# A change to a kernel

A Trainium2 kernel in raw Bass. Each change is traced through the code before it is run; then its result is given, and at the end why.

## The inputs

From the reference program:

~~~python
D_MODEL = 1024
BATCH = 1
SEQ = 256
DEPTH = 2
HEAD_DIM = 64
NSA_HEADS = 8
NSA_KV_HEADS = 2
NSA_GROUP = NSA_HEADS // NSA_KV_HEADS
NSA_WIDTH = NSA_HEADS * HEAD_DIM
KV_WIDTH = NSA_KV_HEADS * HEAD_DIM
CMP_LEN = 32
CMP_STRIDE = 16
CMP_HIDDEN = 2 * HEAD_DIM
SEL_BLOCK = 64
N_SELECT = 16
WINDOW = 512
Q_BLOCK = 128
MASK_VALUE = -1e30
SEL_FORCE = 1e6
CONV_WIDTH = 256
CONV_K = 3
HGRN_HEADS = 4
HGRN_WIDTH = HGRN_HEADS * HEAD_DIM
HGRN_CHUNK = 64
LB_FLOOR = 1e-30
MIX_WIDTH = NSA_WIDTH + CONV_WIDTH + HGRN_WIDTH
ROPE_THETA = 10000.0
MEM_LEN = 256
CROSS_HEADS = 4
CROSS_WIDTH = CROSS_HEADS * HEAD_DIM
N_GROUPS = 4
EXPERTS_PER_GROUP = 8
N_EXPERTS = N_GROUPS * EXPERTS_PER_GROUP
EXPERT_TOP_K = 2
D_EXPERT = 512
RMS_EPS = 1e-6
IN_SIZES = (NSA_WIDTH, KV_WIDTH, KV_WIDTH, KV_WIDTH, KV_WIDTH, KV_WIDTH, KV_WIDTH, NSA_HEADS * 3,
            CONV_WIDTH, CONV_WIDTH, CONV_WIDTH, HGRN_WIDTH, HGRN_WIDTH, HGRN_WIDTH, HGRN_WIDTH)
IN_WIDTH = sum(IN_SIZES)
def setup_inputs(seed: int = 0) -> dict:
    key = jax.random.key(seed)
    ks = jax.random.split(key, 24)
    f32 = jnp.float32
    def nrm(k, shape, scale):
        return jax.random.normal(k, shape, f32) * scale
    def gain(k, shape):
        return 1.0 + 0.1 * jax.random.normal(k, shape, f32)
    D = D_MODEL
    return {
        'x': nrm(ks[0], (BATCH, SEQ, D), 1.0),
        'mem': nrm(ks[1], (BATCH, MEM_LEN, D), 1.0),
        'w_in': nrm(ks[2], (DEPTH, D, IN_WIDTH), D ** -0.5),
        'conv_w': nrm(ks[3], (DEPTH, CONV_K, CONV_WIDTH), CONV_K ** -0.5),
        'cmp_pe': nrm(ks[4], (DEPTH, 2, CMP_LEN, HEAD_DIM), 0.02),
        'cmp_w1': nrm(ks[5], (DEPTH, 2, CMP_LEN * HEAD_DIM, CMP_HIDDEN), (CMP_LEN * HEAD_DIM) ** -0.5),
        'cmp_w2': nrm(ks[6], (DEPTH, 2, CMP_HIDDEN, HEAD_DIM), CMP_HIDDEN ** -0.5),
        'hgrn_lb_logits': nrm(ks[7], (DEPTH, HGRN_WIDTH), 1.0),
        'hgrn_norm': gain(ks[8], (DEPTH, HGRN_WIDTH)),
        'w_out': nrm(ks[9], (DEPTH, MIX_WIDTH, D), MIX_WIDTH ** -0.5),
        'cross_wq': nrm(ks[10], (DEPTH, D, CROSS_WIDTH), D ** -0.5),
        'cross_wkv': nrm(ks[11], (DEPTH, D, 2 * CROSS_WIDTH), D ** -0.5),
        'cross_wo': nrm(ks[12], (DEPTH, CROSS_WIDTH, D), CROSS_WIDTH ** -0.5),
        'router_group_w': nrm(ks[13], (DEPTH, D, N_GROUPS), D ** -0.5),
        'router_group_b': nrm(ks[14], (DEPTH, N_GROUPS), 0.01),
        'router_expert_w': nrm(ks[15], (DEPTH, D, N_EXPERTS), D ** -0.5),
        'router_expert_b': nrm(ks[16], (DEPTH, N_EXPERTS), 0.01),
        'expert_w_gate_up': nrm(ks[17], (DEPTH, N_EXPERTS, D, 2 * D_EXPERT), D ** -0.5),
        'expert_w_down': nrm(ks[18], (DEPTH, N_EXPERTS, D_EXPERT, D), D_EXPERT ** -0.5),
        'norm_mix': gain(ks[19], (DEPTH, D)),
        'norm_cross': gain(ks[20], (DEPTH, D)),
        'norm_mem': gain(ks[21], (DEPTH, D)),
        'norm_ffn': gain(ks[22], (DEPTH, D)),
        'norm_final': gain(ks[23], (D,)),
    }
def setup_inputs(seed=0):
    import zlib
    import numpy as np
    out = dict(_drawn_inputs(seed))
    spreads = {}
    factors = {'cmp_pe': 2.998, 'router_group_b': 4.522}
    for name, (base, spread) in spreads.items():
        noise = np.random.default_rng([zlib.crc32(name.encode()), seed]).standard_normal(out[name].shape)
        drawn = base * np.exp(spread * noise) if base else spread * noise
        out[name] = jnp.asarray(drawn.astype(out[name].dtype))
    for name, factor in factors.items():
        out[name] = (out[name] * factor).astype(out[name].dtype)
    return out
~~~

## The kernel

This version passes the check below. Parts that the changes do not touch are left out, as marked.

~~~python
from contextlib import ExitStack
import concourse.bass as bass
from concourse import mybir
F32 = mybir.dt.float32
BF16 = mybir.dt.bfloat16
U8 = mybir.dt.uint8
I32 = mybir.dt.int32
ALU = mybir.AluOpType
ACT = mybir.ActivationFunctionType
AX = mybir.AxisListType.X
P = 128
D = 1024
EPS = 1e-6
LB_FLOOR = 1e-30
HD = 64
KV = 2
GRP = 4
NCMP = 16
TOP_IDX = 1000.0
SLOTS = 32
BLOCKS = 3
ROWS = BLOCKS * SLOTS
# ... lines 23 to 25 left out
GROUPS = [(br, tt, i, n) for tt, heads in enumerate((((0, 4),), ((0, 2), (2, 2)))) for br in ("sel", "win")
          for i, n in heads]
NN = len(GROUPS)
GROUPS += [("cross", tt, 0, 2) for tt in range(2)]
# ... lines 30 to 43 stand in the diff
PLACE = {name: (b, n) for b, names in USES.items() for n, name in enumerate(names)}
DVE_STEPS, POOL_STEPS = 162, 23
N_UNITS = 12
W2_AT = 8 * (C_CB - C_KW)
UNIT_COLS = [2048, 4096, 4096, 4096, 4096, W2_AT + 128, 4096, 4096, 2048, 4096, 4096, 4096]
LAST_USE = ["memk", "hq", "ksvs", "q1", "cmph", "cmpo", "cc", "hi", "hg", "wo2", "wo3", "co3"]
# ... lines 50 to 56 left out
def hymba(nc, L, x, mem, w_units, w_gu, w_dn, norm_final,
          params, lb_logits, consts, masks, out):
    T = 256
    DEPTH = L
    E = w_gu.shape[1]
    PAIRS = E // 2
# ... lines 63 to 65 left out
    with ctx:
        def sb(name, shape, dt=F32):
            return ctx.enter_context(nc.sbuf_tensor(name, shape, dt))
        def sem(name):
            return ctx.enter_context(nc.semaphore(name))
        banks = [ctx.enter_context(nc.psum_tensor(f"bank{b}", [P, 512], F32)) for b in range(8)]
        h = sb("h", [P, 2, 1024])
        memT = sb("memT", [P, 8, 256])
# ... lines 74 to 80 stand in the diff
        lbf = sb("lbf", [P, DEPTH, 2])
        oml = sb("oml", [P, DEPTH, 2])
        small = sb("small", [P, 254])
        posv = sb("posv", [P, 2, PAIRS, BLOCKS])
        gates = sb("gates", [P, 2, PAIRS, BLOCKS])
        order_i = sb("order_i", [1, E], I32)
        npass_i = sb("npass_i", [1, 2], I32)
        dense = sb("dense", [P, 3, 4096])
        ring = sb("ring", [P, 3, 4096])
        share = sb("share", [P, 12288])
        rest = sb("rest", [P, 4352])
        ident = cst[:, 0:128]
        perm = cst[:, 128:256]
        tri = cst[:, 256:384]
        ones = cst[:, 384:512]
# ... lines 96 to 100 left out
        cmp_ok = cst[:, 1092:1124].rearrange("p (t c) -> p t c", t=2)
        own_block = cst[:, 1124:1132].rearrange("p (i v) -> p i v", v=2)
        block_step = cst[:, 1132:1132 + BLOCKS]
# ... lines 104 to 109 stand in the diff
        def cut(t, sizes):
            at, views = 0, []
            for n in sizes:
# ... lines 113 to 155 left out
        cmp_hv = sb("cmp_hv", [P, GRP, KV * NCMP])
        kc = sb("kc", [P, NCMP])
        gate = sb("gate", [P, 2, 24])
        cvw = sb("cvw", [P, 6])
        (ssq, rs, hsum, hrs, lbt, cmx, csum, crr) = cut(small[:, 0:92], [2, 2, 8, 8, 24, 16, 16, 16])
# ... lines 161 to 164 left out
        (xg_b, ys_b, sgate, hid, ht_b, pm_b, pg_b, pgt_b) = cut(
            rest[:, :], [8 * ROWS, 1024, 768, 768, 384, 2 * ROWS, 2 * ROWS, 256])
        xg = xg_b.rearrange("p (k s) -> p k s", k=8)
        pm = pm_b.rearrange("p (t e s) -> p t e s", t=2, e=BLOCKS)
        pg = pg_b.rearrange("p (t e s) -> p t e s", t=2, e=BLOCKS)
        pgT = pgt_b[0:ROWS, :]
        ys = ys_b[0:ROWS, :]
# ... lines 172 to 179 stand in the diff
        r_top, r_np = ys_b[:, 558:559], ys_b[:, 559:560]
        r_pos = rtile(560, 32)
        r_gate = rtile(624, 32)
# ... lines 183 to 203 left out
        def ev(name):
            of = name[0:2] if name in LEVELS_Q or name in LEVELS_K else name
            if of not in events:
                events[of] = sem(of)
            return events[of]
# ... lines 209 to 214 left out
        s_setup = sem("inputs_loaded")
# ... lines 216 to 221 left out
        pg_of = [sem(f"gated_onehot_ready_{l}") for l in range(DEPTH)]
# ... lines 223 to 234 left out
        def alone(eng):
            eng.nop(nofuse=True)
# ... lines 237 to 240 left out
        def bank_done(ins, use):
            ins.then_inc(filled[PLACE[use][0]], 1)
# ... lines 243 to 246 left out
        def bank_drained(ins, use):
            ins.then_inc(drained[PLACE[use][0]], 1)
# ... lines 249 to 268 left out
        @block.sync
        def _(sp):
            sp.dma_start(mem_raw, mem.rearrange("(t p) d -> p t d", p=P)).then_inc(s_mem, 16)
# ... lines 272 to 278 stand in the diff
                eloaded, odd_loaded = eloaded_of[l], odd_loaded_of[l]
                def load_unit(u):
                    s = u % 3
# ... lines 282 to 288 left out
                def load_expert(pair, s, odd):
                    e = sp.value_load(order_i[0:1, bass.ds(pair * 2 + s % 2, 1)], min_val=0, max_val=E - 1)
# ... lines 291 to 310 left out
                sp.wait_ge(ev("npass_ready"), l + 1)
# ... lines 312 to 320 left out
                def other_rows(t, odd, it):
                    sp.wait_ge(efilled[2], it)
                    alone(sp)
                    load_expert(t % PAIRS, 3, odd)
                def down(t, odd, it):
                    sp.wait_ge(efilled[4], it * 2 - 1)
                    alone(sp)
                    load_expert(t % PAIRS, 5, odd)
                    sp.wait_ge(efilled[5], it * 2 - 1)
                    alone(sp)
                    load_expert(t % PAIRS, 4, odd)
                for t in range(1, 1 + STEPS_AHEAD):
# ... lines 333 to 335 left out
                    sp.wait_ge(efilled[3], t)
# ... lines 337 to 341 left out
                with sp.Fori(STEPS_AHEAD // 2, npass * (PAIRS // 2) - 1) as i:
                    for step in (1, 2):
# ... lines 344 to 347 left out
                        sp.wait_ge(efilled[3], t)
# ... lines 349 to 354 left out
                sp.wait_ge(efilled[3], it + 1)
# ... lines 356 to 359 left out
            sp.dma_start(out.rearrange("(t p) d -> p t d", p=P), xhat[:, :, :]).then_inc(s_out, 16)
            sp.wait_ge(s_out, 16)
        @block.tensor
        def _(pe):
            def mm(out_ap, lhsT, rhs, start, stop):
                return pe.matmul(out_ap, lhsT=lhsT, rhs=rhs, start=start, stop=stop, skip_group_check=True)
# ... lines 366 to 374 left out
            for l in range(DEPTH):
                efilled, edrained = efilled_of[l], edrained_of[l]
                half_read, small_read = half_read_of[l], small_read_of[l]
                onehot_ready, pg_ready = onehot_of[l], pg_of[l]
                def wait(name):
                    pe.wait_ge(ev(name), nth(name, l))
# ... lines 381 to 383 left out
                def project_T(out_ap, lhsT_of, src, rhs_cols=slice(0, 256)):
                    for k in range(8):
                        ins = mm(out_ap, lhsT_of(k), src[:, k, rhs_cols], k == 0, k == 7)
                    return ins
                def project_N(out_ap, unit, c0, c1, src, tt):
                    for k in range(8):
                        ins = mm(out_ap, src[:, k, tt * P:(tt + 1) * P], unit[:, k, c0:c1], k == 0, k == 7)
                    return ins
                def two_T(use, unit, c0, src):
# ... lines 393 to 396 left out
                    bank_done(ins, use)
                def two_N(use, unit, c0, c1, src):
                    bk = bank_free(pe, l, use)
                    n = c1 - c0
# ... lines 401 to 413 stand in the diff
                        pe.wait_ge(edrained_of[l - 1][b], n_pairs + 2)
                    for b in (2, 3):
# ... lines 416 to 419 left out
                turn("x", "mix", 0)
                turn("x", "mix", 1)
# ... lines 422 to 539 left out
                def turn_probs(n):
                    pe.wait_ge(ev("p_scaled"), l * NG + (n + 1))
# ... lines 542 to 547 left out
                def values(n):
                    wait_drained(pe, l, f"t{n}_0")
                    wait_drained(pe, l, f"t{n}_1")
# ... lines 551 to 705 left out
                bank_done(memory_values(1), "memv")
                settled("cq0")
                scores(NN)
                turn("y", "cross", 1)
                cross_query(1)
                turn_probs(NN)
                settled("cq1", "memv")
                scores(NN + 1)
                bank_free(pe, l, "xo0")
                values(NN)
                cross_out(0)
# ... lines 717 to 738 stand in the diff
                def gather(n, b):
                    if b == 0:
                        pe.wait_ge(onehot_ready, n + 1)
                    pe.wait_ge(edrained[b], n + 1)
                    for d in range(4 * b, 4 * b + 4):
                        for tt in range(2):
                            ins = mm(banks[d // 4][:, (d % 4) * ROWS:(d % 4 + 1) * ROWS], xhat[:, tt, d * P:(d + 1) * P],
# ... lines 746 to 751 stand in the diff
                alone(pe)
                npass = pe.value_load(npass_i[0:1, 0:1], min_val=1, max_val=MAXP)
                def pair(t, odd, slot_of):
                    it = t
                    for b in range(2):
                        pe.wait_ge(edrained[b], t + 2)
                        pe.wait_ge(edrained[2 + b], it * 2 + 1)
                    for half in range(2):
                        for e in range(2):
                            expert_loaded(pe, l, t, odd, half * 2 + e)
                        for k in range(4 * half, 4 * half + 4):
                            for n in range(2):
                                for e in range(2):
                                    at = (2 * n + e) * SLOTS
                                    w = slot_of(half * 2 + e)[:, (k % 4) * 1024 + n * 512:(k % 4) * 1024 + (n + 1) * 512]
                                    ins = mm(banks[2][at:at + SLOTS, 0:512], xg[:, k, e * SLOTS:(e + 1) * SLOTS], w,
                                             k == 0, k == 7)
                        ins.then_inc(small_read if half == 0 else efilled[2], 1)
# ... lines 770 to 774 left out
                        ins.then_inc(half_read if half == 0 else efilled[3], 1)
                    gather(t + 1, 0)
                    pe.wait_ge(pg_ready, it + 1)
                    pe.wait_ge(edrained[7], it * 2 + 1)
# ... lines 779 to 782 left out
                    ins.then_inc(efilled[7], 1)
                    pe.wait_ge(edrained[2], it * 2 + 3)
                    pe.wait_ge(edrained[6], it * 2 + 1)
# ... lines 786 to 788 left out
                    pe.wait_ge(edrained[3], it * 2 + 3)
# ... lines 790 to 792 left out
                    ins.then_inc(efilled[6], 1)
                    gather(t + 1, 1)
                    pe.wait_ge(edrained[6], it * 2 + 2)
                    for b in (4, 5):
                        pe.wait_ge(edrained[b], it * 3 + 1)
# ... lines 798 to 806 left out
                    ins.then_inc(efilled[4], 1)
# ... lines 808 to 813 left out
                    ins.then_inc(efilled[5], 1)
                    pe.wait_ge(edrained[7], it * 2 + 2)
                    for n in range(2):
                        pe.wait_ge(edrained[4 + n], it * 3 + 3)
                    for tt in range(2):
                        for n in range(2):
                            b = (6 if tt == 0 else 4) + n
                            mm(banks[b][:, 0:512], pgT[:, tt * P:(tt + 1) * P], ys[:, n * 512:(n + 1) * 512],
                               True, True).then_inc(efilled[b], 1)
# ... lines 823 to 827 left out
        def _(act):
# ... lines 829 to 835 left out
            act.wait_ge(s_setup, 16 * N_SETUP)
# ... lines 837 to 839 left out
            for l in range(DEPTH):
                efilled, edrained = efilled_of[l], edrained_of[l]
                def wait(name):
                    act.wait_ge(ev(name), nth(name, l))
                def drain(use, pairs):
                    bk = bank_full(act, l, use)
                    for out_ap, part, scale in pairs:
                        ins = copy(out_ap, part(bk), scale)
                    return ins
                def squares(stage, tt):
                    return act.activation(xhat[:, tt, :], h[:, tt, :], ACT.Square, accum_out=ssq[:, tt:tt + 1])
                def scale(stage):
                    act.activation(xhat[:, 0, :], h[:, 0, :], ACT.Identity,
                                   scale=rs[:, 0:1]).then_inc(ev("xhat0_" + stage), 1)
# ... lines 854 to 860 stand in the diff
                    bk = bank_full(act, l, f"{prefix}T{2 * tt + 1}")
                    alone(act)
                    for d in range(4):
                        ins = act.activation(xnT[:, 4 + d, tt * P:(tt + 1) * P], bk[:, d * P:(d + 1) * P],
                                             ACT.Identity, scale=pcol(l, gain + 4 + d, 1))
                    bank_drained(ins, f"{prefix}T{2 * tt + 1}")
                def whole(bk):
                    return bk[:, 0:512]
                act.activation(scratch[:, 33:34], ident[:, 0:1], ACT.Exp)
# ... lines 870 to 875 left out
                bank_drained(drain("memk", [(flat(memk), whole, 1.0)]), "memk")
# ... lines 877 to 881 left out
                bank_drained(act.activation(f_b, whole(bk), ACT.Exp, scale=-1.0), "hf")
                bank_drained(drain("hq", [(q_b, whole, HD ** -0.5)]), "hq")
                bank_drained(drain("ksvs", [(kraw[:, 0, :], lambda b: b[:, 0:256], 1.0),
                                            (vv[:, 0:256], lambda b: b[:, 256:512], 1.0)]), "ksvs")
                bank_drained(drain("q0", [(qraw_b[:, 0:512], whole, 1.0)]), "q0")
                bank_drained(drain("q1", [(qraw_b[:, 512:1024], whole, 1.0)]), "q1")
                bk = bank_full(act, l, "cmph")
                act.activation(cmp_e, bk[:, 0:P], ACT.Exp, scale=-1.0).then_inc(ev("cmp_e"), 1)
# ... lines 890 to 894 left out
                bank_drained(ins, "hidT")
                bank_drained(drain("kw", [(kraw[:, 1, :], lambda b: b[:, 0:256], 1.0)]), "kw")
# ... lines 897 to 899 left out
                bank_drained(act.activation(gate[:, :, :], b3[:, :, P:152], ACT.Exp, scale=-1.0), "vwgl")
                def exps(n):
                    nh = GROUPS[n][3]
                    nk = 512 // nh
                    act.wait_ge(ev("max_ready"), l * NG + (n + 1))
                    for v in range(2):
# ... lines 906 to 912 left out
                        bank_drained(ins, f"s{n}_{v}")
                def keep_pT(n):
                    bank_drained(drain(f"t{n}_0", [(pT_of(n)[:, 0:512], whole, 1.0)]), f"t{n}_0")
                wait("cmp_shifted")
                act.activation(cmpP, cmpP, ACT.Exp,
                               scale=HD ** -0.5).then_inc(ev("cmp_exp"), 1)
                exps(0)
                bank_drained(drain("cb", [(cvb_b, whole, 1.0)]), "cb")
                bank_drained(drain("cmp_t", [(cmpPT, lambda b: b[:, 0:256], 1.0)]), "cmp_t")
                exps(1)
                keep_pT(0)
                bank_drained(drain("cc", [(cvc_b, whole, 1.0)]), "cc")
# ... lines 925 to 928 left out
                bank_drained(copy(hgr_b, whole(bk)), "hg")
                wait("o_tile0")
                copy(mixT[:, 0:2, 0:P], two(banks[6][:, 0:512])[:, :, 0:P]).then_inc(ev("mix0_heads01"), 1)
                exps(3)
                keep_pT(2)
                bank_drained(drain("ch", [(cvh_b, whole, 1.0)]), "ch")
                exps(4)
                keep_pT(3)
                for half in range(2):
                    use = f"off_{half}"
                    ao = A_[2].rearrange("p (c h) t -> p c h t", h=2)[:, :, half, :]
                    bank_drained(drain(use, [(ao, lambda b: two(b[:, 0:256]), 1.0)]), use)
                bank_drained(drain("hi", [(hi_b, whole, 1.0)]), "hi")
# ... lines 942 to 946 left out
                bank_drained(drain("o6", [(mixT[:, 0:2, P:256], lambda b: two(b[:, 0:512])[:, :, P:256], 1.0)]), "o6")
                bk = bank_full(act, l, "hot")
                for c in range(2):
                    ins = act.activation(mixT[:, 6 + c, :], bk[:, c * 256:(c + 1) * 256], ACT.Identity,
                                         scale=pcol(l, HNORM + c, 1))
                bank_drained(ins, "hot")
                def keep_queries(tt):
                    bank_drained(drain(f"cq{tt}", [(cq[:, :, tt * P:(tt + 1) * P], lambda b: two(b[:, 0:256]), 1.0)]),
# ... lines 955 to 957 left out
                turned("y", G_CROSS, 0)
                keep_queries(0)
                bank_drained(drain("memv", [(flat(memv), whole, 1.0)]), "memv")
                turned("y", G_CROSS, 1)
                exps(NN)
                keep_queries(1)
                keep_pT(NN)
                exps(NN + 1)
# ... lines 966 to 974 stand in the diff
                alone(act)
                npass = act.value_load(npass_i[0:1, 0:1], min_val=1, max_val=MAXP)
                with act.Fori(0, npass * PAIRS) as t:
                    it = t
                    act.wait_ge(efilled[2], it + 1)
                    act.activation(sgate[UP, 0:512], banks[2][0:HD, 0:512], ACT.Silu).then_inc(edrained[2], 1)
                    act.wait_ge(efilled[3], it + 1)
                    act.activation(sgate[UP, 512:768], banks[3][0:HD, 0:256], ACT.Silu).then_inc(edrained[3], 1)
                    act.wait_ge(efilled[6], it * 2 + 1)
                    act.activation(ht_b, banks[6][:, 0:384], ACT.Copy).then_inc(edrained[6], 1)
                    act.wait_ge(efilled[4], it * 2 + 1)
                    act.activation(ys[0:HD, 0:512], banks[4][0:HD, 0:512], ACT.Copy).then_inc(edrained[4], 1)
                    act.wait_ge(efilled[5], it * 2 + 1)
# ... lines 988 to 990 left out
                    ins.then_inc(edrained[5], 1)
# ... lines 992 to 997 left out
            act.activation(xhat[:, 0, :], h[:, 0, :], ACT.Identity, scale=rs[:, 0:1]).then_inc(ev("xhat0_final"), 1)
        @block.gpsimd
        def _(pool):
# ... lines 1001 to 1006 left out
            pool.wait_ge(s_setup, 16 * N_SETUP)
# ... lines 1008 to 1011 left out
            for l in range(DEPTH):
                chain = Chain(pool, pool_step, l * POOL_STEPS, POOL_STEPS, apart=True)
                def wait(name):
                    pool.wait_ge(ev(name), nth(name, l))
                    alone(pool)
# ... lines 1017 to 1019 left out
                pool.tensor_copy(cvw[:, :], pcol(l, CONVW, 6)).then_inc(ev("conv_w"), 1)
# ... lines 1021 to 1043 left out
                for L in HALVES[1:] + [128]:
# ... lines 1045 to 1055 left out
                    if L == 4:
                        wait_drained(pool, l, "q0")
                        wait_drained(pool, l, "q1")
                        tt_(qrot, qraw, cos.unsqueeze(1).broadcast_to([P, GRP, 256]), ALU.mult).then_inc(ev("q_cos"), 1)
                    if L == 8:
                        wait_drained(pool, l, "ksvs")
                        wait_drained(pool, l, "kw")
                        tt_(krot, kraw, cos.unsqueeze(1).broadcast_to([P, 2, 256]), ALU.mult).then_inc(ev("k_cos"), 1)
# ... lines 1064 to 1074 left out
                                                 cvw[:, c * 3 + tap:c * 3 + tap + 1], None, ALU.mult)
                    chain.link(ins)
                    chain.link(tt_(cvy_b, cvy_b, cvh_b, ALU.add))
# ... lines 1078 to 1084 stand in the diff
            V = dve
            MUL, ADD, SUB, MAX, MIN, EQ, GT, LT = (ALU.mult, ALU.add, ALU.subtract, ALU.max, ALU.min, ALU.is_equal,
                                                   ALU.is_gt, ALU.is_lt)
            setup = Chain(dve, setup_step, 0, None)
            def bc(ap, *shape):
                return ap.broadcast_to([P, *shape])
            def inverse_root(link, y, squares, scale):
                n = y.shape[1]
                x, t = root_x[:, 0:n], root_t[:, 0:n]
                link(V.tensor_scalar(x, squares, scale, EPS, MUL, ADD))
                link(V.tensor_scalar(t.bitcast(I32), x.bitcast(I32), 1, None, ALU.logical_shift_right))
                link(V.tensor_scalar(y.bitcast(I32), t.bitcast(I32), -1.0, float(0x5F3759DF), MUL, ADD))
                for step in range(3):
                    link(V.tensor_tensor(t, y, y, MUL))
                    link(V.scalar_tensor_tensor(t, t, -0.5, x, MUL, MUL))
                    ins = V.scalar_tensor_tensor(y, t, 1.5, y, ADD, MUL)
# ... lines 1101 to 1105 left out
            setup.link(inverse_root(setup.link, rs, ssq, 1.0 / D))
            for tt in range(2):
                V.tensor_scalar(mem_raw[:, tt, :], mem_raw[:, tt, :], rs[:, tt:tt + 1], None,
                                MUL).then_inc(ev("mem_hat"), 1)
# ... lines 1110 to 1116 stand in the diff
            dve.wait_ge(ev("lb_exp"), 1)
            setup.link(V.tensor_reduce(tot_, oml[:, :, :].rearrange("p l c -> p c l"), AX, ADD))
            setup.link(V.reciprocal(tot_, tot_))
            setup.link(V.tensor_tensor(oml[:, :, :], oml[:, :, :], bc(tot_.unsqueeze(1), DEPTH, 2), MUL))
            setup.link(V.tensor_copy(lbf[:, 0, :], oml[:, 0, :]))
            for j in range(1, DEPTH):
                setup.link(V.tensor_tensor(lbf[:, j, :], lbf[:, j - 1, :], oml[:, j, :], ADD))
            setup.link(V.tensor_copy(run, oml[:, 0, :]))
            setup.link(V.tensor_tensor(lbf[:, :, :], lbf[:, :, :], bc(run.unsqueeze(1), DEPTH, 2), SUB))
            setup.link(V.tensor_scalar(oml[:, :, :], lbf[:, :, :], -1.0, 1.0, MUL, ADD))
            setup.link(V.tensor_scalar(lbf[:, :, :], lbf[:, :, :], LB_FLOOR, None, MAX))
            dve.wait_ge(ev("mem_turned"), 1)
            for j in range(4):
                g = bc(pcol(0, G_MEM + 2 * j, 2).unsqueeze(2), 2, 256)
                ins = V.tensor_tensor(xnT[:, 2 * j:2 * j + 2, :], two(banks[j][:, 0:512]), g, MUL)
            ins.then_inc(ev("memG"), 1)
            for j in range(4):
                V.tensor_copy(flat(memT[:, 2 * j:2 * j + 2, :]), banks[j][:, 0:512]).then_inc(drained[j], 1)
            for j in range(4):
                dve.wait_ge(drained[j], 1)
            dve.wait_ge(ev("masks"), 2)
            V.memset(scratch[:, 24:25], 0.0).then_inc(ev("memT_ready"), 1)
            for l in range(DEPTH):
                efilled, edrained = efilled_of[l], edrained_of[l]
                onehot_ready, pg_ready, stepped = onehot_of[l], pg_of[l], stepped_of[l]
                chain = Chain(dve, dve_step, l * DVE_STEPS, DVE_STEPS)
                link = chain.link
                def wait(name):
                    dve.wait_ge(ev(name), nth(name, l))
                def own(name, ins):
                    ins.then_inc(ev(name), 1)
                    wait(name)
# ... lines 1149 to 1155 stand in the diff
                    bk = bank_full(dve, l, f"{prefix}T{2 * tt}")
                    g = bc(pcol(l, gain, 4).unsqueeze(2), 4, P)
                    bank_drained(V.tensor_tensor(xnT[:, 0:4, tt * P:(tt + 1) * P],
                                                 bk[:, 0:512].rearrange("p (d t) -> p d t", d=4), g, MUL),
                                 f"{prefix}T{2 * tt}")
                def add_out(prefix, stage, tt):
                    for n in range(2):
                        use = f"{prefix}{tt * 2 + n}"
                        bk = bank_full(dve, l, use)
                        hh = h[:, tt, n * 512:(n + 1) * 512]
                        bank_drained(V.tensor_tensor(hh, hh, bk[:, 0:512], ADD), use)
                    for n in range(2):
                        wait_drained(dve, l, f"{prefix}{tt * 2 + n}")
                    done(f"h{tt}_{stage}", 28 + tt)
# ... lines 1170 to 1174 left out
                V.tensor_scalar(xhat[:, 1, :], h[:, 1, :], rs[:, 1:2], None, MUL).then_inc(ev("xhat1_mix"), 1)
# ... lines 1176 to 1197 left out
                def level_mask(name, m):
                    for half in range(2):
                        use = f"{name}_{half}"
                        bk = bank_full(dve, l, use)
                        if m > 0:
                            wait_drained(dve, l, f"{prev_level[name]}_{half}")
                        alone(dve)
                        bank_drained(V.copy_predicated(a01[:, :, half, :], bc(lvmask[:, m, :].unsqueeze(1), 4, P),
                                                       bk[:, 0:512].rearrange("p (n t) -> p n t", n=4)), use)
                prev_level = {"lv1": "dg"} | {f"lv{2 * L}": f"lv{L}" for L in HALVES[:-1]}
                def rotate(use, rot, name, last):
                    bk = bank_full(dve, l, use)
                    s = bc(sin.unsqueeze(1), 2, 256)
                    bank_drained(V.tensor_tensor(two(tmp), two(bk[:, 0:512]), s, MUL), use)
# ... lines 1212 to 1227 left out
                def normalise(n):
                    br, tt, i0, nh = GROUPS[n]
                    for v in range(2):
                        wait_drained(dve, l, f"s{n}_{v}")
# ... lines 1232 to 1238 left out
                    V.tensor_tensor(pp, pp, bc(r.unsqueeze(2), 2 * nh, 512 // nh), MUL).then_inc(ev("p_scaled"), 1)
                def keep_pT(n):
                    bk = bank_full(dve, l, f"t{n}_1")
                    bank_drained(V.tensor_copy(pT_of(n)[:, 512:1024], bk[:, 0:512]), f"t{n}_1")
                wait_drained(dve, l, "hq")
# ... lines 1244 to 1254 left out
                bank_drained(ins, "ckv")
# ... lines 1256 to 1262 left out
                bank_drained(V.memset(scratch[:, 26:27], 0.0), "cmph")
# ... lines 1264 to 1275 left out
                bank_drained(V.tensor_tensor(
# ... lines 1277 to 1284 left out
                for v in range(KV):
# ... lines 1286 to 1288 left out
                    bank_drained(V.tensor_tensor(cp4[:, :, v, :], sc,
# ... lines 1290 to 1308 left out
                V.tensor_tensor(cp, cp, bc(crr.unsqueeze(2), 16, NCMP), MUL).then_inc(ev("cmp_p"), 1)
# ... lines 1310 to 1321 left out
                V.tensor_copy(mixT[:, 2:4, 0:P], two(banks[7][:, 0:512])[:, :, 0:P]).then_inc(ev("mix0_heads23"), 1)
# ... lines 1323 to 1343 left out
                bank_drained(V.tensor_tensor(o_, bk[:, 0:512].rearrange("p (g e) -> p g e", e=HD),
# ... lines 1345 to 1349 left out
                bank_drained(V.tensor_copy(mixT[:, 2:4, P:256], two(bk[:, 0:512])[:, :, P:256]), "o7")
# ... lines 1351 to 1353 left out
                turned("y", G_CROSS, 0)
                norm("cross", 1)
                maxima(NN)
                turned("y", G_CROSS, 1)
                normalise(NN)
                keep_pT(NN)
                maxima(NN + 1)
                bk = bank_full(dve, l, "xo0")
                bank_drained(V.tensor_copy(coT[:, :, 0:P], two(bk[:, 0:256])), "xo0")
# ... lines 1363 to 1378 stand in the diff
                    link(V.tensor_tensor(onehot, onehot, bc(iota.unsqueeze(1), 2, n), MUL))
                    link(V.tensor_reduce(r_min, onehot, AX, MIN))
                    link(V.tensor_tensor(onehot, bc(iota.unsqueeze(1), 2, n), bc(r_min.unsqueeze(2), 2, n), EQ))
                link(V.tensor_reduce(r_mg, lg, AX, MAX))
                first_of_max(r_mg, lg, iota_g, 4, r_g1)
                link(V.tensor_scalar(r_in.rearrange("p t (g e) -> p t g e", g=4), bc(r_g1.unsqueeze(3), 2, 4, 8),
                                     1e30, -1e30, MUL, ADD))
                link(V.tensor_tensor(le, le, r_in, ADD))
                link(V.tensor_reduce(r_e1, le, AX, MAX))
                first_of_max(r_e1, le, iota_e, 32, r_o1)
# ... lines 1389 to 1395 stand in the diff
                link(V.tensor_reduce(r_sg, rexp[:, :, 0:4], AX, ADD))
                link(V.scalar_tensor_tensor(r_t, rexp[:, :, 4], 1.0, r_sg, ADD, MUL))
                link(V.reciprocal(r_e1, r_t))
                link(V.tensor_tensor(r_e2, r_e1, rexp[:, :, 4], MUL))
                link(V.tensor_tensor(r_o1, r_o1, bc(r_e1.unsqueeze(2), 2, 32), MUL))
                link(V.tensor_tensor(r_o2, r_o2, bc(r_e2.unsqueeze(2), 2, 32), MUL))
                link(V.tensor_tensor(r_gate, r_o1, r_o2, ADD))
# ... lines 1403 to 1405 left out
                def onehot(n):
                    return V.tensor_tensor(pm, bc(iota_slot.unsqueeze(1).unsqueeze(1), 2, BLOCKS, SLOTS),
                                           bc(pos_cols[:, :, pair_cols(n)].unsqueeze(3), 2, BLOCKS, SLOTS), EQ)
                def next_ranks(n):
                    at = pos_cols[:, :, pair_cols(n)]
                    return V.tensor_tensor(at, at, bc(block_step.unsqueeze(1), 2, BLOCKS), SUB)
                def even_odd(ap):
                    return ap.rearrange("p (n s) -> p n s", s=2)
                def by_size(out_ap, values, i):
# ... lines 1415 to 1422 stand in the diff
                onehot(0).then_inc(onehot_ready, 1)
                wait_drained(dve, l, "pos")
# ... lines 1425 to 1427 left out
                for w in range(2):
                    V.tensor_copy(r_pick[:, :, w, 1 - w], r_swap)
                    ins = V.tensor_scalar(r_pick[:, :, w, w], r_swap, -1.0, 1.0, MUL, ADD)
# ... lines 1431 to 1434 left out
                link(V.tensor_scalar(r_two[:, :, 0], r_two[:, :, 0], 0.5, None, MUL))
                link(V.tensor_reduce(r_top, r_two.rearrange("p n w -> p (n w)"), AX, MAX))
# ... lines 1437 to 1442 stand in the diff
                for tt in range(2):
                    link(by_size(gates[:, tt, :, 0:2], r_gate[:, tt, :], tt))
                V.tensor_scalar(posv[:, :, :, 2], posv[:, :, :, 0], -float(SLOTS), None, ADD)
                link(V.tensor_copy(gates[:, :, :, 2], gates[:, :, :, 0]))
                next_ranks(0).then_inc(stepped, 1)
# ... lines 1448 to 1460 stand in the diff
                    V.tensor_tensor(pg, pm, bc(gate_cols[:, :, pair_cols(t % PAIRS)].unsqueeze(3), 2, BLOCKS, SLOTS),
                                    MUL).then_inc(pg_ready, 1)
# ... lines 1463 to 1467 left out
                    for b, c0, c1 in ((2, 0, 512), (3, 512, 768)):
                        dve.wait_ge(edrained[b], it * 2 + 2)
                        V.tensor_tensor(hid[UP, c0:c1], sgate[UP, c0:c1], banks[b][UP, 0:c1 - c0],
                                        MUL).then_inc(edrained[b], 1)
                    gathered(t + 1)
                    dve.wait_ge(efilled[7], it * 2 + 1)
                    V.tensor_copy(pgT, banks[7][0:ROWS, 0:256]).then_inc(edrained[7], 1)
                    dve.wait_ge(efilled[4], it * 2 + 1)
                    V.tensor_copy(ys[0:HD, 512:1024], banks[4][UP, 0:512]).then_inc(edrained[4], 1)
                    dve.wait_ge(efilled[5], it * 2 + 1)
# ... lines 1478 to 1480 left out
                    ins.then_inc(edrained[5], 1)
                    for tt in range(2):
                        for n in range(2):
                            b = (6 if tt == 0 else 4) + n
                            dve.wait_ge(efilled[b], it * 2 + 2)
                            hh = h[:, tt, n * 512:(n + 1) * 512]
                            V.tensor_tensor(hh, hh, banks[b][:, 0:512], ADD).then_inc(edrained[b], 1)
                    for b in (4, 5):
                        dve.wait_ge(edrained[b], it * 3 + 4)
                    for b in (6, 7):
                        dve.wait_ge(edrained[b], it * 2 + 3)
# ... lines 1492 to 1494 left out
            inverse_root(setup.link, rs, ssq, 1.0 / D).then_inc(ev("rstd_final"), 1)
# ... lines 1496 to 1501 left out
def constants():
# ... lines 1503 to 1505 left out
    inv = (10000.0 ** (-np.arange(half, dtype=np.float32) / half)).astype(np.float32)
    ang = (np.arange(256, dtype=np.float32)[None, :] * inv[p % half][:, None]).astype(np.float32)
    sign = np.where(p % HD < half, -1.0, 1.0)[:, None]
    eye = np.eye(P, dtype=np.float32)
    tok = np.arange(2)[None, :, None] * P + p[:, None, None]
    blk = np.arange(NCMP)[None, None, :]
    ok = ((blk * 16 + 31 <= tok) & (blk < NCMP - 1)).astype(np.float32)
    rows = np.arange(P) // NCMP
    own = np.zeros((P, GRP, KV), np.float32)
    own[p, rows // KV, rows % KV] = 1.0
    f = np.concatenate([
        eye, eye[p ^ half], (p[:, None] < p[None, :]).astype(np.float32), np.ones((P, P), np.float32),
        np.cos(ang), np.sin(ang) * sign,
        np.broadcast_to(np.arange(SLOTS, dtype=np.float32), (P, SLOTS)),
        np.broadcast_to(np.arange(4) - TOP_IDX, (P, 4)), np.broadcast_to(np.arange(32) - TOP_IDX, (P, 32)),
# ... lines 1521 to 1527 stand in the diff
def kernel(**inputs):
    import numpy as _np
# ... lines 1530 to 1534 left out
    def cols(w):
        n = w.shape[1] // P
        return _np.moveaxis(w.reshape(L, n, P, -1), 1, 2).reshape(L, P, -1)
    def rows(w):
        return _np.broadcast_to(w[:, None, :], (L, P, w.shape[-1]))
    conv = _np.moveaxis(a["conv_w"].reshape(L, 3, 2, P), 3, 1).transpose(0, 1, 3, 2).reshape(L, P, 6)
    pe = a["cmp_pe"].reshape(L, 2, 16, 2, HD).transpose(0, 3, 4, 1, 2).reshape(L, P, 32)
    router = _np.concatenate([a["router_group_w"], a["router_expert_w"]], axis=2)
# ... lines 1543 to 1564 left out
    E = a["expert_w_gate_up"].shape[1]
    w_gu = a["expert_w_gate_up"].reshape(L, E, 2, 4, P, 1024).transpose(0, 1, 2, 4, 3, 5).reshape(L, E, 2, P, 4096)
    w_dn = a["expert_w_down"].reshape(L, E, 4, P, 1024).transpose(0, 1, 3, 2, 4).reshape(L, E, P, 4096)
    f, masks = constants()
# ... lines 1569 to 1583 left out
~~~

## The check

Each version is built for the chip and then run in the instruction-level simulator with its race detector on. The run must end, and the outputs must be finite and agree with the reference within bounds. A version can fail by a data race, a semaphore race, a deadlock, NaN or inf, wrong values, a read of memory that it has not written, or a refusal by the build. The simulator fills memory that was never written with NaN and refuses most reads of bytes that still belong to an earlier tile.

## Change 1, to the kernel above

~~~diff
--- before.py
+++ after.py
@@ -30,14 +30,14 @@
 NG = len(GROUPS)
 USES = {
     0: ["xT1", "dg_0", "lv1_0", "lv2_0", "lv4_0", "lv8_0", "cc", "lv16_0", "lv32_0", "ch", "lv64_0", "off_0",
-        "wo0", "wo2", "yT0", "cq0", "yT2", "co0", "co2", "zT0", "zT2"],
+        "wo0", "wo2", "yT0", "cq0", "yT2", "co0", "co2", "zT2"],
     1: ["xT2", "dg_1", "lv1_1", "lv2_1", "lv4_1", "cb", "lv8_1", "lv16_1", "hg", "lv32_1", "lv64_1", "off_1", "hi",
-        "wo1", "wo3", "yT1", "yT3", "cq1", "co1", "co3", "zT1", "zT3", "pos"],
+        "wo1", "wo3", "yT1", "yT3", "cq1", "co1", "co3", "zT3", "pos"],
     2: ["memk", "xT3", "cmph", "vwgl", "cmp_s_0"] + [f"s{n}_0" for n in range(NN)] + ["av"]
        + [f"s{n}_0" for n in range(NN, NG)],
     3: ["xT0", "hf", "ksvs", "cmpo", "cmp_s_1"] + [f"s{n}_1" for n in range(NG)],
-    4: ["hq", "hidT", "rk", "cmp_t"] + [f"t{n}_0" for n in range(NG)],
-    5: ["ckv", "rq0"] + [f"t{n}_1" for n in range(NN)] + ["hot"] + [f"t{n}_1" for n in range(NN, NG)],
+    4: ["hq", "hidT", "rk", "cmp_t"] + [f"t{n}_0" for n in range(NG)] + ["zT0"],
+    5: ["ckv", "rq0"] + [f"t{n}_1" for n in range(NN)] + ["hot"] + [f"t{n}_1" for n in range(NN, NG)] + ["zT1"],
     6: ["q0", "rq1", "o6", "xo0", "rt"],
     7: ["q1", "kw", "o7", "memv", "xo1"],
 }
@@ -74,7 +74,8 @@
         xnT = sb("xnT", [P, 8, 256])
         xhat = sb("xhat", [P, 2, 1024])
         cst = sb("cst", [P, consts.shape[1]])
-        cbf = sb("cbf", [P, 288], BF16)
+        cbf = sb("cbf", [P, 544], BF16)
+        chosen_b = sb("chosen_b", [P, 2, 32], BF16)
         lvmask = sb("lvmask", [P, 8, 128], U8)
         par = sb("par", [P, DEPTH, NPAR])
         lb_in = sb("lb_in", [P, DEPTH, 2])
@@ -104,6 +105,8 @@
         ident_b = cbf[:, 0:128]
         causal_b = cbf[:, 128:256]
         cmp_no_b = cbf[:, 256:288].rearrange("p (t c) -> p t c", t=2)
+        tri_b = cbf[:, 288:416]
+        ones_b = cbf[:, 416:544]
         def pcol(l, a, n):
             return par[:, l, a:a + n]
         G_MIX, G_CROSS, G_MEM, G_FFN, CONVW, PE_C, HNORM, RBIAS, RW = 0, 8, 16, 24, 32, 38, 70, 72, 108
@@ -172,8 +175,8 @@
         UP = slice(HD, P)
         def rtile(at, n):
             return ys_b[:, at:at + 2 * n].rearrange("p (t c) -> p t c", t=2)
-        rl, rlog, r_in, r_o1, r_o2, chosen = [
-            rtile(a, n) for a, n in ((0, 36), (72, 36), (144, 32), (272, 32), (336, 32), (400, 32))]
+        rl, rlog, r_in, r_o1, r_o2 = [
+            rtile(a, n) for a, n in ((0, 36), (72, 36), (144, 32), (272, 32), (336, 32))]
         rexp = rtile(464, 36)
         r_g1 = rtile(536, 4)
         r_mg, r_sg, r_e1, r_e2, r_t, r_min = [ys_b[:, 544 + 2 * i:546 + 2 * i] for i in range(6)]
@@ -272,7 +275,7 @@
             sp.dma_start(cst[:, :], consts).then_inc(s_consts, 16)
             sp.dma_start(par[:, :, :], params.rearrange("l p n -> p l n")).then_inc(s_setup, 16)
             sp.dma_start(h[:, :, :], x.rearrange("(t p) d -> p t d", p=P)).then_inc(s_setup, 16)
-            sp.dma_start(rest[:, 0:1312], masks).then_inc(s_setup, 16)
+            sp.dma_start(rest[:, 0:1568], masks).then_inc(s_setup, 16)
             sp.dma_start(lb_in[:, :, :], lb_logits).then_inc(s_setup, 16)
             for l in range(DEPTH):
                 efilled, half_read, small_read = efilled_of[l], half_read_of[l], small_read_of[l]
@@ -401,13 +404,13 @@
                     for tt in range(2):
                         ins = project_N(bk[:, tt * n:(tt + 1) * n], unit, c0, c1, src, tt)
                     bank_done(ins, use)
-                def turn(prefix, stage, tt):
-                    wait(f"xhat{tt}_{stage}")
+                def turn(prefix, stage, tt, rows=xhat):
+                    wait(f"xhat{tt}_{stage}" if rows is xhat else f"h{tt}_{stage}")
                     for j in range(2):
                         bk = bank_free(pe, l, f"{prefix}T{tt * 2 + j}")
                         for d in range(4):
                             k = 4 * j + d
-                            ins = pe.transpose(bk[:, d * P:(d + 1) * P], xhat[:, tt, k * P:(k + 1) * P], ident)
+                            ins = pe.transpose(bk[:, d * P:(d + 1) * P], rows[:, tt, k * P:(k + 1) * P], ident)
                         bank_done(ins, f"{prefix}T{tt * 2 + j}")
                 if l:
                     for b in (0, 1):
@@ -717,22 +720,25 @@
                 turn_probs(NN + 1)
                 bank_free(pe, l, "xo1")
                 values(NN + 1)
+                turn("z", "ffn", 0, h)
                 cross_out(1)
                 bk = bank_free(pe, l, "rt")
-                for tt in range(2):
-                    turn("z", "ffn", tt)
+                def route(tt):
                     settled(f"zT{2 * tt}", f"zT{2 * tt + 1}")
                     for k in range(8):
                         ins = mm(bk[:, tt * 36:(tt + 1) * 36], xnT[:, k, tt * P:(tt + 1) * P],
                                  pcol(l, RW + k * 36, 36), k == 0, k == 7)
-                bank_done(ins, "rt")
+                    return ins
+                route(0)
+                turn("z", "ffn", 1, h)
+                bank_done(route(1), "rt")
                 wait("chosen")
                 bk = bank_free(pe, l, "pos")
-                mm(bk[:, 0:E], tri, chosen[:, 0, :], True, True)
-                mm(bk[:, E:2 * E], ones, chosen[:, 0, :], True, False)
-                mm(bk[:, E:2 * E], tri, chosen[:, 1, :], False, True)
-                mm(bk[:, 2 * E:3 * E], ones, chosen[:, 0, :], True, False)
-                ins = mm(bk[:, 2 * E:3 * E], ones, chosen[:, 1, :], False, True)
+                mm(bk[:, 0:E], tri_b, chosen_b[:, 0, :], True, True)
+                mm(bk[:, E:2 * E], ones_b, chosen_b[:, 0, :], True, False)
+                mm(bk[:, E:2 * E], tri_b, chosen_b[:, 1, :], False, True)
+                mm(bk[:, 2 * E:3 * E], ones_b, chosen_b[:, 0, :], True, False)
+                ins = mm(bk[:, 2 * E:3 * E], ones_b, chosen_b[:, 1, :], False, True)
                 bank_done(ins, "pos")
                 for b in range(8):
                     wait_drained(pe, l, USES[b][-1])
@@ -746,6 +752,8 @@
                                      pm[:, tt, :, :].rearrange("p e s -> p (e s)"), tt == 0, tt == 1)
                         if d % 4 == 3:
                             ins.then_inc(efilled[d // 4], 1)
+                wait("xhat0_ffn")
+                wait("xhat1_ffn")
                 gather(0, 0)
                 gather(0, 1)
                 wait("npass_ready")
@@ -854,7 +862,7 @@
                 def norm(stage, tt):
                     wait(f"h{tt}_{stage}")
                     squares(stage, tt).then_inc(ev(f"squares{tt}_{stage}"), 1)
-                    if tt == 0:
+                    if tt == 0 and stage != "ffn":
                         wait("rstd0_" + stage)
                         scale(stage)
                 def turned(prefix, gain, tt):
@@ -966,9 +974,13 @@
                 keep_pT(NN + 1)
                 bank_drained(drain("xo1", [(coT[:, :, P:256], lambda b: two(b[:, 0:256]), 1.0)]), "xo1")
                 norm("ffn", 0)
+                turned("z", G_FFN, 0)
                 norm("ffn", 1)
-                turned("z", G_FFN, 0)
                 turned("z", G_FFN, 1)
+                for tt in range(2):
+                    wait(f"rstd{tt}_ffn")
+                    act.activation(xhat[:, tt, :], h[:, tt, :], ACT.Identity,
+                                   scale=rs[:, tt:tt + 1]).then_inc(ev(f"xhat{tt}_ffn"), 1)
                 wait("route_in")
                 act.activation(rexp[:, :, 0:5], rlog[:, :, 0:5], ACT.Exp).then_inc(ev("route_exp"), 1)
                 wait("npass_ready")
@@ -1078,7 +1090,8 @@
                 tt_(flat(mixT[:, 4:6, :]), cvy_b, cvb_b, ALU.mult).then_inc(ev("conv_done"), 1)
                 chain.close()
                 if l + 1 < DEPTH:
-                    wait("npass_ready")
+                    pool.wait_ge(pg_of[l], 2)
+                    alone(pool)
                     gained(xnT[:, :, :], l + 1).then_inc(ev("memG"), 1)
         @block.vector
         def _(dve):
@@ -1110,7 +1123,7 @@
             dve.wait_ge(s_consts, 16)
             dve.wait_ge(s_setup, 16 * N_SETUP)
             V.tensor_copy(lvmask[:, :, :], mask_in).then_inc(ev("masks"), 1)
-            V.tensor_copy(cbf[:, :], rest[:, 1024:1312]).then_inc(ev("masks"), 1)
+            V.tensor_copy(cbf[:, :], rest[:, 1024:1568]).then_inc(ev("masks"), 1)
             mx, tot_, run = lbt[:, 0:2], lbt[:, 2:4], lbt[:, 4:6]
             setup.link(V.tensor_reduce(mx, lb_in[:, :, :].rearrange("p l c -> p c l"), AX, MAX))
             V.tensor_tensor(lbf[:, :, :], lb_in[:, :, :], bc(mx.unsqueeze(1), DEPTH, 2), SUB).then_inc(ev("lb_in"), 1)
@@ -1149,7 +1162,7 @@
                 def norm(stage, tt):
                     wait(f"squares{tt}_{stage}")
                     own(f"rstd{tt}_{stage}", inverse_root(link, rs[:, tt:tt + 1], ssq[:, tt:tt + 1], 1.0 / D))
-                    if tt == 1:
+                    if tt == 1 and stage != "ffn":
                         V.tensor_scalar(xhat[:, 1, :], h[:, 1, :], rs[:, 1:2], None,
                                         MUL).then_inc(ev("xhat1_" + stage), 1)
                 def turned(prefix, gain, tt):
@@ -1363,16 +1376,18 @@
                 normalise(NN + 1)
                 add_out("co", "ffn", 0)
                 keep_pT(NN + 1)
+                turned("z", G_FFN, 0)
                 norm("ffn", 0)
                 add_out("co", "ffn", 1)
-                turned("z", G_FFN, 0)
+                turned("z", G_FFN, 1)
                 norm("ffn", 1)
-                turned("z", G_FFN, 1)
                 bk = bank_full(dve, l, "rt")
                 lg = rl[:, :, 0:4]
                 le = rl[:, :, 4:36]
-                bank_drained(V.tensor_tensor(rl, bk[:, 0:72].rearrange("p (t c) -> p t c", t=2),
-                                             bc(pcol(l, RBIAS, 36).unsqueeze(1), 2, 36), ADD), "rt")
+                for tt in range(2):
+                    ins = V.scalar_tensor_tensor(rl[:, tt, :], bk[:, tt * 36:(tt + 1) * 36], rs[:, tt:tt + 1],
+                                                 pcol(l, RBIAS, 36), MUL, ADD)
+                bank_drained(ins, "rt")
                 wait_drained(dve, l, "rt")
                 def first_of_max(best, vals, iota, n, onehot):
                     link(V.tensor_tensor(onehot, vals, bc(best.unsqueeze(2), 2, n), EQ))
@@ -1389,7 +1404,7 @@
                 link(V.scalar_tensor_tensor(r_in, r_o1, -1e30, le, MUL, ADD))
                 link(V.tensor_reduce(r_e2, r_in, AX, MAX))
                 first_of_max(r_e2, r_in, iota_e, 32, r_o2)
-                own("chosen", V.tensor_tensor(chosen, r_o1, r_o2, ADD))
+                V.tensor_tensor(chosen_b[:, :, :], r_o1, r_o2, ADD).then_inc(ev("chosen"), 1)
                 V.tensor_tensor(rlog[:, :, 0:4], lg, bc(r_mg.unsqueeze(2), 2, 4), SUB)
                 V.tensor_tensor(rlog[:, :, 4], r_e2, r_e1, SUB).then_inc(ev("route_in"), 1)
                 wait("route_exp")
@@ -1415,8 +1430,9 @@
                     link(V.tensor_tensor(r_prod[i], bc(even_odd(values).unsqueeze(2), PAIRS, 2, 2), r_pick, MUL))
                     return V.tensor_reduce(out_ap, r_prod[i], AX, ADD)
                 bk = bank_full(dve, l, "pos")
+                wait("chosen")
                 link(V.scalar_tensor_tensor(r_pos, bk[:, 0:2 * E].rearrange("p (t e) -> p t e", t=2), 1.0,
-                                            chosen, ADD, MUL))
+                                            chosen_b[:, :, :], ADD, MUL))
                 bank_drained(V.tensor_copy(r_cnt, bk[:, 2 * E:3 * E]), "pos")
                 V.tensor_scalar(posv[:, :, 0, 0:2], r_pos[:, :, 0:2], -1.0, None, ADD)
                 link(V.tensor_scalar(posv[:, :, 0, 2], r_pos[:, :, 0], -1.0 - SLOTS, None, ADD))
@@ -1437,6 +1453,13 @@
                 link(V.tensor_scalar(r_steps, iota_slot[:, 0:MAXP], float(SLOTS), r_top, MUL, LT))
                 link(V.tensor_reduce(r_np, r_steps, AX, ADD))
                 own("npass_ready", V.tensor_copy(npass_i[0:1, 0:1], r_np[0:1, :]))
+                def gathered(n):
+                    for b in range(2):
+                        dve.wait_ge(efilled[b], n + 1)
+                        g = bc(pcol(l, G_FFN + 4 * b, 4).unsqueeze(2), 4, ROWS)
+                        V.tensor_tensor(xg[:, 4 * b:4 * b + 4, :], banks[b][:, 0:4 * ROWS].rearrange("p (d s) -> p d s", d=4),
+                                        g, MUL).then_inc(edrained[b], 1)
+                gathered(0)
                 link(V.tensor_scalar(r_pos, r_pos, -1.0, None, ADD))
                 for tt in range(2):
                     link(by_size(posv[:, tt, :, 0:2], r_pos[:, tt, :], tt))
@@ -1448,13 +1471,6 @@
                 chain.close()
                 alone(dve)
                 npass = dve.value_load(npass_i[0:1, 0:1], min_val=1, max_val=MAXP)
-                def gathered(n):
-                    for b in range(2):
-                        dve.wait_ge(efilled[b], n + 1)
-                        g = bc(pcol(l, G_FFN + 4 * b, 4).unsqueeze(2), 4, ROWS)
-                        V.tensor_tensor(xg[:, 4 * b:4 * b + 4, :], banks[b][:, 0:4 * ROWS].rearrange("p (d s) -> p d s", d=4),
-                                        g, MUL).then_inc(edrained[b], 1)
-                gathered(0)
                 with dve.Fori(0, npass * PAIRS) as t:
                     it = t
                     dve.wait_ge(onehot_ready, t + 1)
@@ -1521,7 +1537,8 @@
         ok.reshape(P, 32), own.reshape(P, 8),
         np.broadcast_to(np.array([2 * SLOTS, SLOTS, 2 * SLOTS]), (P, BLOCKS))], axis=1).astype(np.float32)
     bf = np.concatenate([
-        eye, np.where(p[None, :] > p[:, None], -1e30, 0.0), (1.0 - ok.reshape(P, 32)) * -1e30], axis=1)
+        eye, np.where(p[None, :] > p[:, None], -1e30, 0.0), (1.0 - ok.reshape(P, 32)) * -1e30,
+        (p[:, None] < p[None, :]), np.ones((P, P))], axis=1)
     s, t = p[:, None], p[None, :]
     masks = [s == t] + [(s // (2 * L) == t // (2 * L)) & (s % (2 * L) < L) & (t % (2 * L) >= L) for L in HALVES]
     return f, np.concatenate([np.stack(masks, 1).reshape(P, -1), bf], axis=1).astype(np.float32)
~~~

### Trace

1. Hunks in order.
- `USES`: `zT0` moves from bank 0 to the tail of bank 4, and `zT1` from bank 1 to the tail of bank 5.
- Buffers: `cbf` goes from 288 to 544 bf16 columns, `chosen_b` [P,2,32] bf16 is new, and `tri_b` and `ones_b` view `cbf`. The fp32 `chosen` view of `ys_b` is removed.
- SP: the mask load into `rest` goes from 1312 to 1568 columns.
- PE: `turn` gains `rows`, and the ffn stage transposes `h`. The router is split by `route`, the rank matmuls are bf16, and `xhat0_ffn`/`xhat1_ffn` waits precede `gather(0, 0)`.
- ACT: `scale` is skipped for ffn, and both `xhat` tiles are written after `turned`.
- Pool: waits on `pg_of[l]` at 2 instead of `npass_ready`.
- DVE: wider `cbf` copy, reordered ffn, `rs` in the router bias, `chosen` without its own wait, `gathered(0)` moved earlier.
- `constants`: two more 128-column blocks.

2. Bank 4: can `zT0` overwrite live probabilities? The use before `zT0` is `t{NN+1}_0`. ACT drains it with `keep_pT(NN+1)`. PE runs `values(NN + 1)`, which begins `wait_drained(pe, l, f"t{n}_0")` and `_1`, before `turn("z", "ffn", 0, h)`. Both banks 4 and 5 are therefore drained before the transposes, whatever `bank_free` does. DVE then reads bank 4 and ACT bank 5, so no bank has two engines on it. The increments of `drained[4]` come from ACT and then DVE, ordered through PE's fill. No two of them can satisfy the same wait out of turn.

3. Remaining bank order. `zT2` now follows `co2` in bank 0, `zT3` follows `co3` in bank 1, and `pos` follows `zT3`. `cross_out(1)` is issued before `turn("z", "ffn", 1, h)`, and `add_out("co", "ffn", 1)` before `h1_ffn`. The final `wait_drained(pe, l, USES[b][-1])` now names `zT0` and `zT1` for banks 4 and 5, both drained once per layer.

4. Deadlock over the new order?
- PE: `values(NN+1)`, z0, `cross_out(1)`, `route(0)`, z1, `route(1)`.
- DVE: `add_out` 0, `keep_pT`, `turned` 0, `norm` 0, `add_out` 1, `turned` 1, `norm` 1, `rt`.
- ACT: `xo1`, squares 0, `turned` 0, squares 1, `turned` 1, two `xhat` writes.

z0 needs `h0_ffn`, given by the first DVE item; co0/co1 come from the earlier `cross_out(0)`. DVE `norm` 0 needs squares 0, which needs h0 and, ahead of it on ACT, `xo1`, filled by `values(NN+1)` after DVE's `keep_pT`, which stands before `norm` 0. `add_out` 1 needs `cross_out(1)`, whose `xo1` drain ACT issues before its ffn work. `route(0)` settles `zT0` and `zT1`, both before anything that needs h1. z1 needs h1. `norm` 1 needs squares 1, which ACT issues before its `turned` 1. `rstd1_ffn` needs nothing after it. No cycle.

5. Is the router value right? `xnT` now holds `h` transposed times the gain, without the row scale. The logits are `bk * rs[:, tt] + RBIAS`, from `scalar_tensor_tensor(..., MUL, ADD)`. The row scale is per token, and tokens are the output partitions of `route`, so it factors out of the sum. The operation has one PSUM tensor input, a [P,1] scalar and an SBUF tensor, which is legal: the Trainium skill allows VectorE one PSUM tensor input. `rs` is settled by `own(f"rstd{tt}_...")`, which waits on its own increment, so the stale-scalar hazard does not arise.

6. Does `route(1)` disturb `route(0)` in bank 6? Its first matmul has start set, clearing written bits over the bank, but the first group is complete and its data is kept. `bk` inside `route` is the layer's name and `turn` has its own local, so it still means `rt`.

7. `xhat` ordering. ACT `squares` uses `xhat[:, tt, :]` as a dump, then ACT writes `xhat` after `wait(f"rstd{tt}_ffn")`, which follows DVE's wait for the squares. The writes carry `xhat0_ffn` and `xhat1_ffn`, and PE waits for both before `gather(0, 0)`. Each event has one incrementer per layer. PE reads `h`, ACT reads `h`, and DVE's next write of `h[:, 0]` comes in the expert loop after `efilled`, downstream of the gather. Closed.

8. `chosen_b`. DVE writes it with `then_inc(ev("chosen"), 1)`; PE waits `chosen` before the matmuls. Later `r_o1` and `r_o2` are overwritten, which is a write after the add's read. In between stand `route_in`, on a later instruction of the same FIFO engine, and `wait("route_exp")`. The add lies behind that round trip. DVE's own read of `chosen_b` follows `bank_full` of `pos` and `wait("chosen")`. Both matmul operands are bf16, 0 and 1 are exact, and sums stay at most 256 in fp32 PSUM. The values are exact.

9. `tri_b` and `ones_b`. Masks grew to 1024+544=1568 columns: 128+128+32+128+128=544 matches `cbf`. The offsets 288 and 416 match the concatenation order. DVE waits `16 * N_SETUP` and copies `rest[:, 1024:1568]`; the DMA count is unchanged. `rest` has 4352 columns. Whether another setup view uses columns 1312 to 1567 stands in left-out lines; in the printed cut they are `ys_b` 544 to 799, whose printed uses are router-time.

10. Space. The growth is 512 + 128 = 640 bytes. Printed tensors: `h`, `memT`, `xnT`, `xhat` 32768; `cst` about 4540; `cbf` 1088; `chosen_b` 128; `lvmask` 1024; `par` about 3168 (RW 108 plus 288); `dense`, `ring`, `share` 147456; `rest` 17408; `small` 1016; `posv`, `gates` 768; the small others about 976. The sum is about 210340 against about 208 KiB. About 2500 bytes remain for unseen tensors; the total cannot be formed exactly.

11. `gathered(0)` earlier: can it hang? It waits `efilled[0]` and `efilled[1]` at 1, from `gather(0, ·)`. That needs `onehot_ready` at 1 (`onehot(0)`, earlier on DVE), both `xhat` events, and `edrained[b]` at 1. That first increment is in left-out lines, but the DVE stretch from the new place to the old is printed in full and holds no `edrained` increment. PE runs both gathers before `wait("npass_ready")`. No cycle.

12. Does the earlier `edrained` release PE too soon? `pair(0)` may now start while DVE still runs `by_size`. PE writes banks 2 and 3, and ACT may write `sgate[UP, ...]`. DVE's remaining router reads are `r_pos`, `r_gate` and scratch. The first two lie at `ys_b` 560 to 687. Writes of `ys` come only after `hid`, which DVE makes in its loop after `chain.close()`. The places of `r_pick` and `r_prod` are in left-out lines; they would conflict inside `sgate` or `xg`. `ys_b` has 336 columns beyond 688, enough for such tiles. `next_ranks(0)` edits `posv`, not `pm`, which `gather(0)` reads.

13. Pool waits `pg_of[l]` at 2. DVE increments it once per trip and makes npass·16 ≥ 16 trips, so 2 is reached. By then `route` has long finished with `xnT`, and the experts read `xg` and `xhat`. DVE's loop shows no wait on Pool, so no cycle; one engine increments it.

14. Forecast. The printed lines show no fault. The riskiest new access is the early release of `pair(0)`, closed for the visible buffers by `hid` being made only after `chain.close()`; the unseen scratch places and space margin remain. A pass is expected.

Verdict before the run: it passes the check (chance of passing: 77 in 100).

### Result

The version passed the check. It also gave the right result on a Trainium2 chip.

## Why change 1 passed

A near version deadlocked:

~~~text
DeadlockException: Deadlock detected!
simulate(): machine quiescent with 33 timeline(s) still parked — deadlock:
  core 0 I-2657: parked on SemWait { wait: SyncWait { sync_type: semaphore, id: 108, ant_name: Some("bank0_drained"), wait_mode: sem_ge_imm, wait_value: Some(20), wait_reg: None }, receive_overhead_ns: 29 }
  core 0 I-4727: parked on SemWait { wait: SyncWait { sync_type: semaphore, id: 101, ant_name: Some("bank1_filled"), wait_mode: sem_ge_imm, wait_value: Some(21), wait_reg: None }, receive_overhead_ns: 4 }
[cut]
~~~

From that version to this one:

~~~diff
--- before.py
+++ after.py
@@ -31,12 +31,12 @@
 USES = {
     0: ["xT1", "dg_0", "lv1_0", "lv2_0", "lv4_0", "lv8_0", "cc", "lv16_0", "lv32_0", "ch", "lv64_0", "off_0",
-        "wo0", "wo2", "yT0", "cq0", "yT2", "co0", "co2", "zT0", "zT2"],
+        "wo0", "wo2", "yT0", "cq0", "yT2", "co0", "co2", "zT2"],
     1: ["xT2", "dg_1", "lv1_1", "lv2_1", "lv4_1", "cb", "lv8_1", "lv16_1", "hg", "lv32_1", "lv64_1", "off_1", "hi",
-        "wo1", "wo3", "yT1", "yT3", "cq1", "co1", "co3", "zT1", "zT3", "pos"],
+        "wo1", "wo3", "yT1", "yT3", "cq1", "co1", "co3", "zT3", "pos"],
     2: ["memk", "xT3", "cmph", "vwgl", "cmp_s_0"] + [f"s{n}_0" for n in range(NN)] + ["av"]
        + [f"s{n}_0" for n in range(NN, NG)],
     3: ["xT0", "hf", "ksvs", "cmpo", "cmp_s_1"] + [f"s{n}_1" for n in range(NG)],
-    4: ["hq", "hidT", "rk", "cmp_t"] + [f"t{n}_0" for n in range(NG)],
-    5: ["ckv", "rq0"] + [f"t{n}_1" for n in range(NN)] + ["hot"] + [f"t{n}_1" for n in range(NN, NG)],
+    4: ["hq", "hidT", "rk", "cmp_t"] + [f"t{n}_0" for n in range(NG)] + ["zT0"],
+    5: ["ckv", "rq0"] + [f"t{n}_1" for n in range(NN)] + ["hot"] + [f"t{n}_1" for n in range(NN, NG)] + ["zT1"],
     6: ["q0", "rq1", "o6", "xo0", "rt"],
     7: ["q1", "kw", "o7", "memv", "xo1"],
~~~

PE issues `turn("z", "ffn", 0, h)` before `cross_out(1)`, so the first z transposes precede `co2` and `co3`. A place in a `USES` list is also a semaphore count: a use waits until every earlier use of its bank is drained. That rule comes from the code (`PLACE`, `bank_free`); the body of `bank_free` is not printed.

In the near version bank 0 ends `"co0", "co2", "zT0", "zT2"`. `zT0` has index 19. The setup increments `drained[0]` once as well, so `zT0` needs 20, and the 20th increment is the drain of `co2`. PE fills `co2` only in `cross_out(1)`, behind that wait. The message shows `bank0_drained` parked at 20. The other printed wait, `bank1_filled` at 21, is likely ACT's for `zT1` (index 20 in bank 1), which the parked PE never fills.

Here `zT0` and `zT1` stand last in banks 4 and 5, after `t{NN+1}_0` and `t{NN+1}_1`. `values(NN + 1)` waits for both drains before the transposes, so those counts are already met. `zT2` and `zT3` keep places after `co2` and `co3`, which agrees with the issue order. The original kernel was protected by running both z turns after `cross_out(1)`.

The trace in hindsight. The forecast was right. Steps 2 to 4 decided it: step 2 names the previous use of banks 4 and 5 as drained before the transposes, step 3 matches `zT2` and `zT3` to the issue order, and step 4 walks the three queues. One clause is false: step 9 says that the printed uses of `ys_b` 544 to 799 are router-time, but the expert loop also writes those columns, in `V.tensor_copy(ys[0:HD, 512:1024], banks[4][UP, 0:512])`. That write comes long after the setup copy of the masks, so the conclusion stands. 

Step 10's 210340 bytes and step 9's 1568 columns recount correctly. Steps 9 to 12 leaned on left-out lines: other setup views of `rest`, unseen tensors, the first `edrained` increment, and the places of `r_pick` and `r_prod`. The passing build settles the space. The pass also means that the simulator met no race from the scratch places or the earlier `gathered(0)` on this input.

To carry over. When a bank use is issued earlier than before in a kernel whose waits count uses by their place in a list, check that every use listed before it in that bank is also issued before it on the filling engine; otherwise its wait needs a drain that lies behind itself.
